# A change to a kernel

A Trainium2 kernel in raw Bass. Each change is traced through the code before it is run; then its result is given, and at the end why.

## The inputs

From the reference program:

~~~python
D_MODEL = 1024
BATCH = 1
SEQ = 256
DEPTH = 1
CHUNK = 64
Q_BLOCK = 128
MEM_LEN = 256
EPS = 1e-6
MLA_HEADS = 4
MLA_Q_RANK = 256
MLA_KV_RANK = 128
MLA_NOPE = 64
MLA_ROPE = 32
MLA_V = 128
ROPE_THETA = 10000.0
FOX_HEADS = 4
FOX_DIM = 64
CHK_HEADS = 4
CHK_DIM = 64
CHK_LEFT = 8
BAND = (CHK_LEFT + 1) * CHUNK
REL_MAX = 128
REL_SIZE = (CHUNK - 1) + REL_MAX + 1
A_WIDTH = MLA_HEADS * MLA_V
B_WIDTH = FOX_HEADS * FOX_DIM
C_WIDTH = CHK_HEADS * CHK_DIM
MIX_WIDTH = A_WIDTH + B_WIDTH + C_WIDTH
IN_SIZES = (MLA_Q_RANK, MLA_KV_RANK, MLA_ROPE,
            B_WIDTH, B_WIDTH, B_WIDTH, FOX_HEADS,
            C_WIDTH, C_WIDTH, C_WIDTH)
IN_WIDTH = sum(IN_SIZES)
IN_SPLIT_POINTS = tuple(int(v) for v in np.cumsum(IN_SIZES)[:-1])
CROSS_HEADS = 4
CROSS_DIM = 128
CROSS_WIDTH = CROSS_HEADS * CROSS_DIM
FFN_HIDDEN = ((-(-(8 * D_MODEL) // 3) + 255) // 256) * 256
DEPTH_2 = 2
N_EVEN = (DEPTH_2 + 1) // 2
N_ODD = DEPTH_2 // 2
GM_GROUPS = 4
GM_CH = D_MODEL // 8
def setup_inputs(seed=0):
    out = dict(first_inputs(seed))
    for name, value in second_inputs(seed + 1).items():
        if name != "x":
            out[name + "_2"] = value
    return out
def setup_inputs(seed=0):
    import zlib
    import numpy as np
    out = dict(_drawn_inputs(seed))
    spreads = {}
    factors = {'norm_cross': 8.0,
     'norm_mem': 6.01,
     'norm_mix_2': 5.898,
     'norm_ffn_2': 38.6,
     'ev_g_v_2': 41.723,
     'ev_b_s_2': 30.842,
     'ev_pool_scale_2': 22.169,
     'od_lam_q1_2': 64.0,
     'od_lam_k1_2': 64.0,
     'od_lam_q2_2': 131.375,
     'od_lam_k2_2': 7.397,
     'od_g_sub_2': 200.0,
     'final_norm_2': 22.5,
     'norm_ffn': 5.046}
    for name, (base, spread) in spreads.items():
        noise = np.random.default_rng([zlib.crc32(name.encode()), seed]).standard_normal(out[name].shape)
        drawn = base * np.exp(spread * noise) if base else spread * noise
        out[name] = jnp.asarray(drawn.astype(out[name].dtype))
    for name, factor in factors.items():
        out[name] = (out[name] * factor).astype(out[name].dtype)
    return out
~~~

## The kernel

This version passes the check below. Parts that the changes do not touch are left out, as marked.

~~~python
from contextlib import ExitStack
import numpy as np
import concourse.bass as bass
from concourse import mybir
P = 128
D = 1024
KT = D // P
T = 256
NB = T // P
EPS = 1e-6
NEG = -1e30
MLA_H, NOPE, ROPE, MLA_V = 4, 64, 32, 128
# ... lines 13 to 15 left out
HEADS8, TOPK, NKEYS = 8, 16, 128
SETS = 2 * HEADS8
TILES = NKEYS
# ... lines 19 to 29 left out
AX = mybir.AxisListType.X
SLOTS = 3
SLOT = 4096
E_SLOTS = 3
# ... lines 34 to 39 stand in the diff
                  ("norm_mem", 8), ("norm_ffn", 8), ("final_norm", 8), ("c", 8), ("ada_b", 96),
                  ("norm_mix_2", 16), ("norm_ffn_2", 16), ("g_v", 4), ("pool_scale", 4), ("b_s", 4),
                  ("g_sub", 1), ("final_norm_2", 8), ("f_bias", 4)):
    COLS[_name] = (_at, _n)
# ... lines 44 to 53 left out
    order += [("od", i) for i in range(6)] + [("odo", 0), ("odo", 1)] + [("pq", 1, i) for i in range(4)]
    return order
STREAM = _plan()
WIN = (0, 416, 928, 1188, 1700, 1956)
# ... lines 58 to 63 stand in the diff
        def sb(name, n, dt=F32):
            return ctx.enter_context(nc.sbuf_tensor(name, [P, n], dt))
        sems = {}
        def sem(name):
            if name not in sems:
                sems[name] = ctx.enter_context(nc.semaphore(name))
            return sems[name]
        shared = (("HN", NB * D), ("HT", KT * T), ("ring", SLOTS * SLOT),
                  ("arena", T * NKEYS))
        with ExitStack() as whole_floats:
            hn_flat, ht_flat, ring, arena = [whole_floats.enter_context(nc.sbuf_tensor(name, [P, n], F32))[:, :] for name, n in shared]
# ... lines 75 to 79 left out
        HN = hn_flat.rearrange("p (b n) -> p b n", b=NB)
        HT = ht_flat.rearrange("p (k t) -> p k t", k=KT)
        X = sb("X", NB * D)[:, :].rearrange("p (b n) -> p b n", b=NB)
        cols = sb("cols", NCOLS)
        ident = sb("ident", P)[:, :]
        iota = sb("iota", P)[:, :]
# ... lines 86 to 89 left out
        slots_t = sb("slots_t", 3 * T)[:, :].rearrange("p (a t) -> p a t", a=3)
        pos_i = sb("pos_i", NB, I32)
        ps = ctx.enter_context(nc.psum_tensor("ps", [P, 8, 512], F32))
# ... lines 93 to 98 left out
            def take(self, n, dt=None):
                a = arena[:, self.at:self.at + n]
                self.at += n
                assert self.at <= T * NKEYS, self.at
                return a if dt is None else a.bitcast(dt)
        def r3(a, n):
            return a.rearrange("p (a b) -> p a b", a=n)
# ... lines 106 to 166 left out
        dqk = three.take(2 * 2 * D).rearrange("p (a b n) -> p a b n", a=2, b=2)
        dq_t = r3(three.take(8 * T), 8)
        dk_t = r3(three.take(8 * T), 8)
        do = r3(three.take(2 * D), NB)
        dtmp = r3(three.take(2 * 512), 2)
        s_buf3 = three.take(2 * D).rearrange("p (u m k) -> p u m k", u=2, m=4)
        p_buf3 = three.take(2 * D).rearrange("p (u m k) -> p u m k", u=2, m=4)
# ... lines 174 to 179 stand in the diff
        top_v = ch.take(2 * SETS * TOPK).rearrange("p (a m k) -> p a m k", a=2, k=TOPK)
        top_i = ch.take(2 * SETS * TOPK, U32).rearrange("p (a m k) -> p a m k", a=2, k=TOPK)
        top_f = ch.take(2 * SETS * TOPK).rearrange("p (a m k) -> p a m k", a=2, k=TOPK)
        cand = r3(ch.take(SETS * CANDS), SETS)
        cw = r3(ch.take(SETS * CANDS), SETS)
        fin_v = r3(ch.take(2 * P), SETS)
        fin_p = ch.take(2 * P, U32)
        fin_ij = r3(ch.take(4 * P, U32), 2)
        fin_f = r3(ch.take(6 * P), 3)
        eq = ch.take(2 * 1024).rearrange("p (a n) -> p a n", a=2)
        chosen = ch.take(6 * P).rearrange("p (a b m) -> p a b m", a=3, b=2)
        chosen_h = chosen.rearrange("p a b (h k) -> p a h b k", h=8)
        gsum = ch.take(2 * 16).rearrange("p (a m) -> p a m", a=2)
# ... lines 193 to 199 stand in the diff
        fz = r3(small[:, 2:34], 4).rearrange("p a (b h) -> p a b h", b=2)
        mx = r3(sb("mx", 12)[:, :], 3)
        sums = r3(sb("sums", 12)[:, :], 3)
# ... lines 203 to 209 left out
        def norm(src, dst, segs, junk=None):
# ... lines 211 to 243 left out
        def unit_of(kind, b, g=0):
# ... lines 245 to 294 left out
        tile_no = {}
# ... lines 296 to 305 left out
        def wait_weights(eng, name):
            i = chunk_no[name]
            eng.wait_ge(sem(f"arrived{i % SLOTS}"), 16 * (i // SLOTS + 1))
# ... lines 309 to 314 left out
        def drained(ins, name):
            ins.then_inc(sem(f"drained{tile_no[name] % 8}"), 1)
        exp_u = r3(ring[:, 0:3 * D], E_SLOTS)
        exp_v = r3(ring[:, 3 * D:6 * D], E_SLOTS)
        exp_ul = r3(ring_r[:, 0:3 * D], E_SLOTS)
# ... lines 320 to 325 stand in the diff
        act_l = r3(hn_r[:, 0:512], 2)
        act_h = r3(hn_r[:, 512:1024], 2)
        g2_row = hn_flat[:, 1024:2048]
        hot = hn_flat.rearrange("p (u a t n) -> p u a t n", u=2, a=2, t=GROUP)
        NG = T // GROUP
        block = ctx.enter_context(nc.Block())
        @block.tensor
        def _(pe):
            def claim(name):
                i = len(tile_no)
                tile_no[name] = i
                if i >= 8:
                    pe.wait_ge(sem(f"drained{i % 8}"), i // 8)
                return ps[:, i % 8, :]
            def publish(ins, name):
                ins.then_inc(sem(f"filled{tile_no[name] % 8}"), 1)
                return sem(f"filled{tile_no[name] % 8}"), tile_no[name] // 8 + 1
# ... lines 343 to 372 left out
            def turn(norm, nk=KT):
# ... lines 374 to 440 left out
            pe.wait_ge(sem("made"), 3)
# ... lines 442 to 471 left out
            pe.wait_ge(sem("stored"), STORED["win"])
# ... lines 473 to 487 left out
            pe.wait_ge(sem("stored"), STORED["wcq"])
# ... lines 489 to 532 left out
            def experts(l):
                turn(f"peer_{l}")
                pe.wait_ge(sem("h_ready"), H_READY[f"peer_{l}"])
                for i in range(4):
                    name = ("pq", l, i)
                    wait_weights(pe, name)
                    for j in range(2):
                        h = 2 * i + j
                        turned(name, (name, j), HT, r3(weights(name), KT)[:, :, j * 256:(j + 1) * 256], 256)
                        pe.wait_ge(sem("keys_loaded"), 16 * (l + 1))
                        pe.wait_ge(sem("stored"), STORED[f"pq_{l}_{h}"])
                        t = claim((f"sc_{l}", h))
                        for s in range(2):
                            for b in range(NB):
# ... lines 547 to 552 stand in the diff
                    for a in range(3):
                        mm = pe.transpose(t[:, a * P:(a + 1) * P], chosen[:, a, b, :], ident)
# ... lines 555 to 573 stand in the diff
                    pe.wait_ge(sem(f"drained{bank}"), (len(tile_no) - 1 - bank) // 8 + 1)
                def expert_scores(j, ready):
                    pe.wait_ge(sem("expert_u"), ready)
                    for k in range(KT):
                        c = slice(k * P, (k + 1) * P)
                        mm = in_parts(ps[:, 4 + j % 2, 0:T], (exp_uh[:, j % 2, c], exp_ul[:, j % E_SLOTS, c]),
                                           (ht_high[:, k, :], ht_low[:, k, :]), k == 0, k == KT - 1)
                    mm.then_inc(sem("expert_scored"), 1)
                def expert_values(j, ready, first=False, last=False):
                    pe.wait_ge(sem("expert_gated"), ready)
                    pe.wait_ge(sem("expert_v"), ready)
                    for b in range(NB):
                        for half in range(2):
                            t, c = slice(b * P, (b + 1) * P), slice(half * 512, (half + 1) * 512)
                            mm = in_parts(ps[:, 2 * b + half, :], (act_h[:, j % 2, t], act_l[:, j % 2, t]),
                                               (exp_vh[:, j % 2, c], exp_vl[:, j % E_SLOTS, c]), first, last)
# ... lines 590 to 607 stand in the diff
            wait_weights(pe, ("ev", 0))
            turned(("ev", 0), ("ev", 0), HT, r3(weights(("ev", 0)), KT), 512)
            next_fold()
            for i in (1, 2):
                wait_weights(pe, ("ev", i))
                rows(("ev", i), ("ev", i), HT, r3(weights(("ev", i)), KT), 512)
# ... lines 614 to 616 left out
            pe.wait_ge(sem("stored"), STORED["ev"])
# ... lines 618 to 656 left out
            pe.wait_ge(sem("stored"), STORED["od"])
# ... lines 658 to 667 left out
        def _(act):
            own = [0]
            def step(ins):
                own[0] += 1
                ins.then_inc(sem("act_steps"), 1)
            def settle():
                act.wait_ge(sem("act_steps"), own[0])
# ... lines 675 to 695 left out
            def stored(name):
# ... lines 697 to 699 left out
                act.sem_inc(sem("stored"), 1)
# ... lines 701 to 729 left out
            act.wait_ge(sem("made"), 3)
# ... lines 731 to 763 left out
            for name, dst in (("mq_t", mq_t), ("mk_t", mk_t)):
                for b in range(NB):
                    put(dst[0:QK, :, b * P:(b + 1) * P], (name, b, 0), src=lambda t: r3(t[0:QK, :], 4))
                    i = tile_no[(name, b, 0)]
                    act.wait_ge(sem(f"drained{i % 8}"), i // 8 + 1)
                    act.sem_inc(sem("heads_turned"), 1)
# ... lines 770 to 780 left out
            for b in range(NB):
                put(cross_t[:, :, b * P:(b + 1) * P], ("cross_t", b, 0), src=lambda t: r3(t, 4))
                i = tile_no[("cross_t", b, 0)]
                act.wait_ge(sem(f"drained{i % 8}"), i // 8 + 1)
                act.sem_inc(sem("heads_turned"), 1)
            root("ffn", "wco")
            for i in range(FT // 2):
                if i >= 2:
                    act.wait_ge(sem("act_ready"), i - 1)
                put(silu_g[:, i % 2], (("gu", i), 0), ACT.Silu)
                t = tile_no[(("gu", i), 0)]
                act.wait_ge(sem(f"drained{t % 8}"), t // 8 + 1)
# ... lines 793 to 802 stand in the diff
                        h = 2 * i + j
                        put(pq_t[:, 2 * h:2 * h + 2].rearrange("p a t -> p (a t)"), ((("pq", l, i), j), 0))
# ... lines 805 to 828 stand in the diff
                put(ug_t[:, 2 * i:2 * i + 2].rearrange("p a t -> p (a t)"), (("ev", 0), i), ACT.Gelu)
            for b in range(NB):
                put(vg[:, b, :], (("ev", 1), b), ACT.Gelu)
            stored("vg")
# ... lines 833 to 836 left out
            for g in range(0, 4, 2):
                put(pl_t[:, g:g + 2].rearrange("p a t -> p (a t)"), ("pool", g))
                i = tile_no[("pool", g)]
                act.wait_ge(sem(f"drained{i % 8}"), i // 8 + 1)
                act.sem_inc(sem("pooled"), 1)
# ... lines 842 to 862 left out
            act.activation(lam2, lam2, ACT.Exp).then_inc(sem("lam_exp"), 1)
            for a, (name, dst) in enumerate((("dq_t", dq_t), ("dk_t", dk_t))):
                for b in range(NB):
                    for h in (0, 4):
                        put(dst[:, h:h + 4, b * P:(b + 1) * P], (name, b, h), src=lambda t: r3(t, 4))
                        i = tile_no[(name, b, h)]
                        act.wait_ge(sem(f"drained{i % 8}"), i // 8 + 1)
                        act.sem_inc(sem("heads_turned"), 1)
# ... lines 871 to 879 left out
        def _(dve):
            own = [0]
            def step(ins):
                own[0] += 1
                ins.then_inc(sem("dve_steps"), 1)
            def settle(but=0):
                if own[0] > but:
                    dve.wait_ge(sem("dve_steps"), own[0] - but)
# ... lines 888 to 913 left out
                    ins = dve.tensor_scalar(n["dst"](b)[:, lo:hi], n["src"](b)[:, lo:hi], r[:, i:i + 1], None, ALU.mult)
# ... lines 915 to 921 left out
            def gain(name, dst, g, shift=None, nk=KT):
                ins = None
                for b in range(NB):
                    for i in range(0, nk, 4):
                        j = min(i + 4, nk)
                        t = wait_tile(dve, (name, b, i))
                        if shift is None:
                            part = dst[:, i:j, b * P:(b + 1) * P]
                            ins = dve.tensor_tensor(part, r3(t[:, 0:(j - i) * P], j - i), bc(g[:, i:j], P), ALU.mult)
# ... lines 931 to 950 left out
            def add_to_x(tiles, row=None, norm=None):
                for n, ((b, half), name) in enumerate(tiles):
                    t = wait_tile(dve, name)
                    part = X[:, b, half * 512:(half + 1) * 512]
# ... lines 955 to 968 left out
            def soft(u):
                k = u["no"] % 3
                for half in range(2):
                    t = wait_tile(dve, ("s", u["no"], half))
                    dst = u["s"][:, 2 * half:2 * half + 2, :]
                    if u["mask"] is None:
                        ins = dve.tensor_scalar(dst, r3(t, 2), u["scale"], None, ALU.mult)
                    else:
# ... lines 977 to 980 left out
                        ins = dve.scalar_tensor_tensor(out=dst, in0=r3(t, 2), scalar=u["scale"], in1=mask, op0=ALU.mult, op1=ALU.add)
# ... lines 982 to 984 left out
            def weigh(u):
# ... lines 986 to 996 left out
                if u["kind"] in ("fox", "chk"):
                    dst = u["out"].rearrange("p (a b n) -> p b a n", a=2, b=2)
                    src = t[:, 0:n].rearrange("p (b a n) -> p b a n", a=2, b=2)
                    w = w.rearrange("p (b a) -> p b a", b=2).unsqueeze(3).to_broadcast([P, 2, 2, u["dv"]])
                else:
                    dst = r3(u["out"] if u["kind"] != "diff" else dtmp[:, k, :], 4)
                    src, w = r3(t[:, 0:n], 4), bc(w, u["dv"])
# ... lines 1004 to 1020 left out
            def modulation_sum():
# ... lines 1022 to 1029 left out
                for k in range(KT):
                    for h in range(2):
                        part, wk = acc[:, h * 256:(h + 1) * 256], w[:, k, h * 256:(h + 1) * 256]
                        if k == 0:
                            ins = dve.tensor_scalar(part, wk, cact[:, 0:1], None, ALU.mult)
                        else:
                            settle(1)
                            ins = dve.scalar_tensor_tensor(out=part, in0=wk, scalar=cact[:, k:k + 1], in1=part, op0=ALU.mult, op1=ALU.add)
# ... lines 1038 to 1041 left out
            def modulation_put():
# ... lines 1043 to 1045 left out
                at_ = 48 * l + 4 * j
# ... lines 1047 to 1066 left out
            dve.memset(ones, 1.0).then_inc(sem("made"), 1)
            dve.memset(eps, EPS).then_inc(sem("made"), 1)
            dve.memset(unit, 1.0).then_inc(sem("made"), 1)
# ... lines 1070 to 1080 left out
            dve.wait_ge(sem("stored"), STORED["pc"])
# ... lines 1082 to 1088 left out
            dve.wait_ge(sem("stored"), STORED["mla"])
# ... lines 1090 to 1132 left out
            for i in range(FT // 2):
                dve.wait_ge(sem("silu"), i + 1)
                t = wait_tile(dve, (("gu", i), 1))
                ins = dve.tensor_tensor(act_t[:, 2 * i:2 * i + 2, :], r3(silu_g[:, i % 2], 2), r3(t, 2), ALU.mult)
# ... lines 1137 to 1150 left out
            def end_rows(name, dst):
                dve.wait_ge(sem("normed"), NB * NORMS[name]["no"] + NB)
                for half in range(2):
                    t = wait_tile(dve, ("spread", name, 4 * half))
                    for b in range(NB):
                        ins = dve.tensor_tensor(dst[:, b, half * 512:(half + 1) * 512], HN[:, b, half * 512:(half + 1) * 512], t, ALU.mult)
# ... lines 1157 to 1162 left out
                dve.sem_inc(sem("x_ready"), NB)
            end_rows("end1", X)
            def experts(l):
# ... lines 1166 to 1186 left out
                for i in range(4):
                    m = slice(4 * i, 4 * i + 4)
                    for h in (2 * i, 2 * i + 1):
                        dve.wait_ge(sem("stored"), STORED[f"sc_{l}_{h}"])
# ... lines 1191 to 1207 left out
                    step(dve.tensor_copy(whole_p, p_))
                    settle(3)
                    step(dve.tensor_tensor(fin_v[:, m], fin_v[:, m], bc(gsum[:, 0, m], TOPK), ALU.subtract))
# ... lines 1211 to 1217 stand in the diff
                    step(dve.scalar_tensor_tensor(out=row, in0=whole_p, scalar=-64.0, in1=row, op0=ALU.add, op1=ALU.max))
                    settle()
                    step(dve.scalar_tensor_tensor(out=whole_p, in0=whole_p, scalar=16.0, in1=whole_p, op0=ALU.is_lt, op1=ALU.mult))
# ... lines 1221 to 1226 left out
                    for a in range(2):
                        e = eq[:, a].rearrange("p (m k n) -> p m k n", m=4, k=TOPK)
                        settle(1)
                        step(dve.tensor_tensor(e, e, top_f[:, a, m].unsqueeze(2).to_broadcast([P, 4, TOPK, TOPK]), ALU.mult))
                    for a in range(2):
                        settle(1 + a)
# ... lines 1233 to 1299 stand in the diff
                    if more_u:
                        dve.wait_ge(sem("split_steps"), at_(done + 2, 4))
                        low(ul, u, uh).then_inc(sem("expert_u"), 1)
                    dve.wait_ge(sem("split_steps"), at_(done + 2 + more_u, 4))
# ... lines 1304 to 1318 stand in the diff
                dve.wait_ge(sem("expert_used"), (l + 1) * (TILES + 1))
                for b in range(NB):
                    for half in range(2):
                        tmp = diag_3[:, half * 512:(half + 1) * 512]
                        settle()
                        step(dve.tensor_tensor(tmp, ps[:, 2 * b + half, :], g2_row[:, half * 512:(half + 1) * 512], ALU.mult))
                        settle()
                        part = X[:, b, half * 512:(half + 1) * 512]
                        step(dve.tensor_tensor(part, part, tmp, ALU.add))
                    settle()
                    dve.sem_inc(sem("x_ready"), 1)
# ... lines 1330 to 1341 left out
            dve.wait_ge(sem("stored"), STORED["vg"])
# ... lines 1343 to 1349 left out
            dve.sem_inc(sem("v_var"), 1)
# ... lines 1351 to 1356 left out
            dve.sem_inc(sem("spatial_in"), 1)
            for g in range(0, 4, 2):
                t = wait_tile(dve, ("mixed", g))
                drained(dve.tensor_tensor(HT[:, 4 + g:6 + g, :], r3(t, 2), bc(col("pool_scale", g, 2), T), ALU.mult), ("mixed", g))
            dve.wait_ge(sem("stored"), STORED["ev"])
            for b in range(NB):
                part = HT[:, 0:4, b * P:(b + 1) * P]
                t = wait_tile(dve, ("spatial", b))
                drained(dve.tensor_tensor(part, r3(t, 4), bc(col("g_v"), P), ALU.mult), ("spatial", b))
# ... lines 1366 to 1372 left out
            dve.wait_ge(sem("stored"), STORED["g1_0"])
# ... lines 1374 to 1424 left out
            for a in range(2):
                dve.wait_ge(sem("stored"), STORED[f"od{2 * a + 1}"])
# ... lines 1427 to 1433 left out
                dve.sem_inc(sem("roped"), 1)
# ... lines 1435 to 1439 left out
            dve.sem_inc(sem("y_ready"), 1)
# ... lines 1441 to 1443 left out
            dve.wait_ge(sem("stored"), STORED["g1_1"])
# ... lines 1445 to 1451 left out
        def _(sp):
            sp.dma_start(X.rearrange("p b n -> p (b n)"), d["x"]).then_inc(sem("x_loaded"), 16)
            sp.dma_start(cols[:, :], d["cols"]).then_inc(sem("consts"), 16)
            sp.dma_start(ident, d["perm"][:, 0:P]).then_inc(sem("consts"), 16)
            sp.dma_start(iota, d["perm"][:, P:2 * P]).then_inc(sem("consts"), 16)
            def load(i):
                name = STREAM[i]
                if i >= SLOTS:
                    s, v = released[STREAM[i - SLOTS]]
                    sp.wait_ge(s, v)
                sp.dma_start(weights(name), d["stream"][i, :, 0:SIZE.get(name, SLOT)]).then_inc(sem(f"arrived{i % SLOTS}"), 16)
            def load_experts(l):
                for j in range(SLOTS):
                    i = chunk_no[("pq", l, 3)] - j
# ... lines 1466 to 1489 stand in the diff
            load(0)
            sp.dma_start(mem.rearrange("p b n -> p (b n)"), d["mem"]).then_inc(sem("mem_loaded"), 16)
            load(1)
            sp.dma_start(arena[:, 0:3 * 2 * T], d["masks"]).then_inc(sem("masks"), 16)
            sp.dma_start(rot.rearrange("p b n -> p (b n)"), d["rot"]).then_inc(sem("masks"), 16)
            sp.dma_start(relb.rearrange("p b h k -> p (b h k)"), d["rel"]).then_inc(sem("masks"), 16)
            sp.dma_start(pos_i[:, :], d["pos"]).then_inc(sem("masks"), 16)
            for i in range(2, len(STREAM)):
                name = STREAM[i]
                if name == ("evs",):
                    sp.wait_ge(sem("x_ready"), X_READY["end1"])
                    sp.dma_start(pool_mat.rearrange("p s g t -> p (s g t)"), d["pool"]).then_inc(sem("pool_mat"), 16)
                    sp.dma_start(tri_2, d["masks"][:, 4 * T:4 * T + P]).then_inc(sem("pool_mat"), 16)
                if name == ("evs",):
                    load_keys(0)
                if name == ("od", SLOTS):
                    sp.wait_ge(sem("x_ready"), X_READY["peer_0"])
# ... lines 1507 to 1510 left out
                if name == ("pq", 0, 3):
                    sp.dma_start(causal_3.rearrange("p b k -> p (b k)"), d["masks"][:, 0:2 * T]).then_inc(sem("consts3"), 16)
                    sp.dma_start(inv_f, d["inv_f"]).then_inc(sem("consts3"), 16)
                    sp.dma_start(lam_in.rearrange("p a n -> p (a n)"), d["lam"]).then_inc(sem("consts3"), 16)
            sp.wait_ge(sem("x_ready"), X_READY["end2"])
            for b in range(NB):
                sp.dma_start(out[0, b * P:(b + 1) * P, :], HN[:, b, :]).then_inc(sem("written"), 16)
            sp.wait_ge(sem("written"), 16 * NB)
# ... lines 1519 to 1526 left out
def _layout(a):
# ... lines 1528 to 1532 left out
    for i, name in enumerate(STREAM):
        kind, j = name[0], name[1] if len(name) > 1 else 0
# ... lines 1535 to 1586 left out
    turns = (q.astype(f)[:, None] * inv[None, :]).astype(f)
# ... lines 1588 to 1620 left out
~~~

## The check

Each version is built for the chip and then run in the instruction-level simulator with its race detector on. The run must end, and the outputs must be finite and agree with the reference within bounds. A version can fail by a data race, a semaphore race, a deadlock, NaN or inf, wrong values, a read of memory that it has not written, or a refusal by the build. The simulator fills memory that was never written with NaN and refuses most reads of bytes that still belong to an earlier tile.

## Change 1, to the kernel above

~~~diff
--- before.py
+++ after.py
@@ -34,6 +34,10 @@
 STEP = 6
 CANDS = 16 + 7 * 8 + 8
 GROUP = 4
+P_SLOTS = 4
+CHOICE_TILES, GATE_TILES = 20, 12
+EARLY = CHOICE_TILES + GATE_TILES
+LATE = TILES - EARLY
 COLS = {}
 _at = 0
 for _name, _n in (("norm_mix", 8), ("q_norm", 2), ("kv_norm", 1), ("out_norm", 8), ("norm_cross", 8),
@@ -58,6 +62,10 @@
 IN_PARTS = [("od", i) for i in range(1, 6)]
 SIZE = {("mla",): 2 * 384 + 768, ("evs",): 1024, ("down", 5): 2048}
 SIZE |= {("win", i): KT * (WIN[i + 1] - WIN[i]) for i in range(5)}
+def gate_steps(g):
+    every = range(GATE_TILES * KT * g // (T // GROUP), GATE_TILES * KT * (g + 1) // (T // GROUP))
+    return [(CHOICE_TILES + n, [s % KT for s in every if s // KT == n]) for n in sorted({s // KT for s in every})]
+VALUES = [*range(CHOICE_TILES, EARLY), *range(CHOICE_TILES), *range(EARLY, TILES)]
 def program(nc, d, out):
     ctx = ExitStack()
     with ctx:
@@ -174,6 +182,8 @@
         pt_buf3 = three.take(2 * D).rearrange("p (u m a q) -> p u m a q", u=2, m=4, a=2)
         diag_3 = three.take(D)
         ch = Region()
+        early = r3(ch.take(CHOICE_TILES * T), CHOICE_TILES)
+        early_t = early.rearrange("p i t -> p t i")
         pq_t = r3(ch.take(SETS * T), SETS)
         sc = ch.take(2 * SETS * P).rearrange("p (s b n) -> p s b n", b=2, s=SETS)
         sw = ch.take(2 * SETS * P).rearrange("p (s b n) -> p s b n", b=2, s=SETS)
@@ -193,7 +203,7 @@
         keys_at = T * NKEYS - SETS * NKEYS
         keys_t = r3(arena[:, keys_at:], SETS)
         assert max(two.at, three.at, ch.at) <= keys_at
-        gates = arena[:, :].rearrange("p (t i) -> p t i", i=NKEYS)
+        gates = arena[:, CHOICE_TILES * T:].rearrange("p (t i) -> p t i", i=TILES - CHOICE_TILES)
         ones = sb("ones", P)[:, :]
         eps = small[:, 0:1]
         unit = small[:, 1:2]
@@ -320,6 +330,8 @@
         exp_vl = r3(ring_r[:, 3 * D:6 * D], E_SLOTS)
         exp_uh = r3(ring_r[:, 6 * D:8 * D], 2)
         exp_vh = r3(ring_r[:, 8 * D:10 * D], 2)
+        meanwhile = r3(ring[:, 0:3 * D], GATE_TILES)
+        pre_u = r3(ring[:, 6 * D:10 * D], P_SLOTS)
         ht_high = r3(ring_r[:, 10 * D:12 * D], KT)
         ht_low = r3(ht_r, KT)
         act_e = r3(hn_flat[:, 0:512], 2)
@@ -547,6 +559,20 @@
                                 mm = pe.matmul(t[:, (2 * s + b) * P:(2 * s + b + 1) * P], pq_t[:, 2 * h + s, b * P:(b + 1) * P],
                                                keys_t[:, 2 * h + s, :], start=True, stop=True)
                         publish(mm, (f"sc_{l}", h))
+                for bank in range(8):
+                    pe.wait_ge(sem(f"drained{bank}"), (len(tile_no) - 1 - bank) // 8 + 1)
+                def early_scores(n, steps):
+                    if 0 in steps:
+                        pe.wait_ge(sem(f"early_u{n % P_SLOTS}_arrived"), 16 * (l * EARLY // P_SLOTS + n // P_SLOTS + 1))
+                        if n >= 2:
+                            pe.wait_ge(sem("early_kept"), l * EARLY + n - 1)
+                    for k in steps:
+                        mm = pe.matmul(ps[:, 4 + n % 2, 0:T], pre_u[:, n % P_SLOTS, k * P:(k + 1) * P], HT[:, k, :],
+                                       start=(k == 0), stop=(k == KT - 1))
+                    if KT - 1 in steps:
+                        mm.then_inc(sem("expert_scored"), 1)
+                for n in range(CHOICE_TILES):
+                    early_scores(n, range(KT))
                 pe.wait_ge(sem("chosen"), l + 1)
                 for b in range(NB):
                     t = claim((f"slots_{l}", b))
@@ -555,19 +581,19 @@
                     publish(mm, (f"slots_{l}", b))
                 for bank in range(8):
                     pe.wait_ge(sem(f"drained{bank}"), (len(tile_no) - 1 - bank) // 8 + 1)
-                def gate_products(u, ready, stored):
-                    pe.wait_ge(sem("hot"), ready)
-                    if stored is not None:
-                        pe.wait_ge(sem("gates_stored"), stored)
+                def gate_products(g):
+                    u = g % 2
+                    pe.wait_ge(sem("hot"), l * NG + g + 1)
+                    if g >= 2:
+                        pe.wait_ge(sem("gates_kept"), l * NG + g - 1)
                     for t in range(GROUP):
                         mm = pe.matmul(ps[:, 6 + u, t * P:(t + 1) * P], hot[:, u, 1, t, :], hot[:, u, 0, t, :],
                                        start=True, stop=True)
                     mm.then_inc(sem("gates_made"), 1)
-                for u in range(2):
-                    gate_products(u, l * NG + u + 1, None)
-                with pe.Fori(1, NG // 2) as i:
-                    for u in range(2):
-                        gate_products(u, i * 2 + (l * NG + u + 1), i * 2 + (l * NG + u - 1))
+                for g in range(NG):
+                    gate_products(g)
+                    for n, steps in gate_steps(g):
+                        early_scores(n, steps)
                 spread(f"g2_{l}", hn_flat)
                 pe.wait_ge(sem("g2_row"), l + 1)
                 for bank in range(8):
@@ -590,18 +616,19 @@
                     mm.then_inc(sem("expert_used"), 1)
                 base = l * TILES
                 pe.wait_ge(sem("ht_split"), l + 1)
-                pe.sem_inc(sem("expert_used"), 1)
-                for n in range(2):
-                    expert_scores(n, base + n + 1)
-                expert_values(0, base + 1, first=True)
-                turns = (TILES - 2) // STEP - 1
+                for n in range(EARLY - 1):
+                    expert_values(n, base + n + 1, first=(n == 0))
+                expert_scores(EARLY, l * LATE + 1)
+                expert_values(EARLY - 1, base + EARLY)
+                turns = (LATE - 2) // STEP
                 with pe.Fori(0, turns) as i:
-                    for j in range(1, STEP + 1):
-                        expert_scores(j + 1, i * STEP + (base + j + 2))
-                        expert_values(j, i * STEP + (base + j + 1))
-                for n in range(turns * STEP + 1, TILES):
+                    for j in range(STEP):
+                        n = EARLY + j
+                        expert_scores(n + 1, i * STEP + (l * LATE + j + 2))
+                        expert_values(n, i * STEP + (base + n + 1))
+                for n in range(EARLY + turns * STEP, TILES):
                     if n + 1 < TILES:
-                        expert_scores(n + 1, base + n + 2)
+                        expert_scores(n + 1, l * LATE + n + 2 - EARLY)
                     expert_values(n, base + n + 1, last=(n == TILES - 1))
             turn("mix_0")
             pe.wait_ge(sem("h_ready"), H_READY["mix_0"])
@@ -793,10 +820,6 @@
                 act.sem_inc(sem("silu"), 1)
             root("end1", "down")
             def experts(l):
-                def gate_exp(i):
-                    act.wait_ge(sem("gate_in"), 4 * l + i + 1)
-                    act.activation(chosen_h[:, 2, 2 * i:2 * i + 2], fin_v[:, 4 * i:4 * i + 4].rearrange("p (h b) k -> p h b k", b=NB), ACT.Exp)\
-                       .then_inc(sem("gate_exp"), 1)
                 root(f"peer_{l}", f"mix_{l}")
                 for i in range(4):
                     for j in range(2):
@@ -805,24 +828,30 @@
                         stored(f"pq_{l}_{h}")
                         put(sc[:, 2 * h:2 * h + 2].rearrange("p s b n -> p (s b n)"), (f"sc_{l}", h))
                         stored(f"sc_{l}_{h}")
-                    if i:
-                        gate_exp(i - 1)
-                gate_exp(3)
+                def keep_scores(n):
+                    act.wait_ge(sem("expert_scored"), l * TILES + n + 1)
+                    dst = early[:, n] if n < CHOICE_TILES else meanwhile[:, n - CHOICE_TILES]
+                    act.activation(dst, ps[:, 4 + n % 2, 0:T], ACT.Gelu).then_inc(sem("early_kept"), 1)
+                for n in range(CHOICE_TILES):
+                    keep_scores(n)
+                act.wait_ge(sem("gate_in"), l + 1)
+                act.activation(chosen_h[:, 2], fin_v.rearrange("p (h b) k -> p h b k", b=NB), ACT.Exp).then_inc(sem("gate_exp"), 1)
                 act.wait_ge(sem("slots"), 2 * l + 2)
-                def keep_gates(u, made, at_):
-                    act.wait_ge(sem("gates_made"), made)
-                    act.activation(arena[:, bass.ds(at_, GROUP * P)], ps[:, 6 + u, :], ACT.Copy).then_inc(sem("gates_stored"), 1)
-                with act.Fori(0, NG // 2) as i:
-                    for u in range(2):
-                        keep_gates(u, i * 2 + (l * NG + u + 1), i * (2 * GROUP * P) + u * GROUP * P)
+                for g in range(NG):
+                    act.wait_ge(sem("gates_made"), l * NG + g + 1)
+                    act.activation(gates[:, g * GROUP:(g + 1) * GROUP, :], r3(ps[:, 6 + g % 2, :], GROUP)[:, :, CHOICE_TILES:], ACT.Copy)\
+                       .then_inc(sem("gates_stored"), 1)
+                    for n, steps in gate_steps(g):
+                        if KT - 1 in steps:
+                            keep_scores(n)
                 for i in range(0, 8, 4):
                     put(g2_row[:, i * P:(i + 4) * P], ("spread", f"g2_{l}", i))
                 i = tile_no[("spread", f"g2_{l}", 4)]
                 act.wait_ge(sem(f"drained{i % 8}"), i // 8 + 1)
                 act.sem_inc(sem("g2_row"), 1)
-                with act.Fori(0, TILES // 2) as i:
+                with act.Fori(0, LATE // 2) as i:
                     for a in range(2):
-                        act.wait_ge(sem("expert_scored"), i * 2 + (l * TILES + a + 1))
+                        act.wait_ge(sem("expert_scored"), i * 2 + (l * TILES + EARLY + a + 1))
                         act.activation(act_e[:, a, :], ps[:, 4 + a, 0:T], ACT.Gelu).then_inc(sem("expert_act"), 1)
             root("mix_0", "end1")
             for i in range(2):
@@ -1211,7 +1240,8 @@
                     settle(1)
                     step(dve.tensor_copy(fin_f[:, 0:2, q], fin_ij[:, :, q]))
                     settle()
-                    dve.sem_inc(sem("gate_in"), 1)
+                    if i == 3:
+                        dve.sem_inc(sem("gate_in"), 1)
                     step(dve.tensor_scalar(row, row, -1.0, 0.0, ALU.add, ALU.max))
                     step(dve.scalar_tensor_tensor(out=column, in0=whole_p, scalar=72.0, in1=column, op0=ALU.is_lt, op1=ALU.mult))
                     settle(1)
@@ -1233,67 +1263,107 @@
                         picked = eq[:, a].rearrange("p (h b k n) -> p h b k n", h=2, b=NB, n=TOPK)
                         for b in range(NB):
                             step(dve.tensor_reduce(chosen_h[:, a, 2 * i:2 * i + 2, b], picked[:, :, b], AX, ALU.add))
-                    dve.wait_ge(sem("gate_exp"), 4 * l + i + 1)
-                    gate = chosen_h[:, 2, 2 * i:2 * i + 2]
-                    step(dve.tensor_reduce(gsum[:, 1, m].rearrange("p (h b) -> p h b", b=NB), gate, AX, ALU.add))
-                    settle()
-                    step(dve.reciprocal(gsum[:, 0, m], gsum[:, 1, m]))
-                    settle()
-                    step(dve.tensor_tensor(gate, gate, gsum[:, 0, m].rearrange("p (h b) -> p h b", b=NB).unsqueeze(3).to_broadcast([P, 2, NB, TOPK]), ALU.mult))
-                    settle()
+                dve.wait_ge(sem("gate_exp"), l + 1)
+                gate = chosen_h[:, 2]
+                step(dve.tensor_reduce(gsum[:, 1].rearrange("p (h b) -> p h b", b=NB), gate, AX, ALU.add))
+                settle()
+                step(dve.reciprocal(gsum[:, 0], gsum[:, 1]))
+                settle()
+                step(dve.tensor_tensor(gate, gate, gsum[:, 0].rearrange("p (h b) -> p h b", b=NB).unsqueeze(3).to_broadcast([P, 8, NB, TOPK]), ALU.mult))
+                settle()
                 dve.sem_inc(sem("chosen"), 1)
                 for b in range(NB):
                     t = wait_tile(dve, (f"slots_{l}", b))
                     drained(dve.tensor_copy(slots_t[:, :, b * P:(b + 1) * P], r3(t[:, 0:3 * P], 3)), (f"slots_{l}", b))
                     wait_own_tile((f"slots_{l}", b))
                     dve.sem_inc(sem("slots"), 1)
-                def one_hots(u, at_):
-                    rows_of = slots_t[:, 0, bass.ds(at_, GROUP)].unsqueeze(2).to_broadcast([P, GROUP, P])
+                def one_hots(g):
+                    u, at_ = g % 2, g * GROUP
+                    if g >= 2:
+                        dve.wait_ge(sem("gates_made"), l * NG + g - 1)
+                    rows_of = slots_t[:, 0, at_:at_ + GROUP].unsqueeze(2).to_broadcast([P, GROUP, P])
                     dve.tensor_tensor(hot[:, u, 0], iota.unsqueeze(1).to_broadcast([P, GROUP, P]), rows_of, ALU.is_equal)
                     for t in range(GROUP):
-                        ins = dve.tensor_scalar(hot[:, u, 1, t, :], iota, slots_t[:, 1, bass.ds(at_ + t, 1)],
-                                                slots_t[:, 2, bass.ds(at_ + t, 1)], ALU.is_equal, ALU.mult)
+                        ins = dve.tensor_scalar(hot[:, u, 1, t, :], iota, slots_t[:, 1, at_ + t:at_ + t + 1],
+                                                slots_t[:, 2, at_ + t:at_ + t + 1], ALU.is_equal, ALU.mult)
                     ins.then_inc(sem("hot"), 1)
-                for u in range(2):
-                    one_hots(u, u * GROUP)
-                with dve.Fori(1, NG // 2) as i:
-                    for u in range(2):
-                        dve.wait_ge(sem("gates_made"), i * 2 + (l * NG + u - 1))
-                        one_hots(u, i * (2 * GROUP) + u * GROUP)
-                dve.wait_ge(sem("gates_stored"), (l + 1) * NG)
+                def gate_early(g):
+                    dve.wait_ge(sem("gates_stored"), l * NG + g + 1)
+                    if g == 0:
+                        dve.wait_ge(sem("early_kept"), l * EARLY + CHOICE_TILES)
+                    part = early_t[:, g * GROUP:(g + 1) * GROUP, :]
+                    dve.tensor_tensor(part, r3(ps[:, 6 + g % 2, :], GROUP)[:, :, 0:CHOICE_TILES], part, ALU.mult).then_inc(sem("gates_kept"), 1)
+                for g in range(NG):
+                    one_hots(g)
+                    if g >= 2:
+                        gate_early(g - 2)
+                for g in (NG - 2, NG - 1):
+                    gate_early(g)
                 diagonal(f"g2_{l}", hn_flat, mod(l, 5))
                 def high(dst, src):
                     return dve.tensor_copy(dst, src)
                 def low(dst, src, h):
                     return dve.tensor_tensor(dst, src, h.bitcast(F32), ALU.subtract)
-                def arrived(kind, n, turn=None):
-                    s = n % E_SLOTS
-                    count = 16 * (l * len(range(s, TILES, E_SLOTS)) + n // E_SLOTS + 1)
-                    dve.wait_ge(sem(f"expert_{kind}{s}_arrived"), count if turn is None else turn * (16 * STEP // E_SLOTS) + count)
-                settle()
+                settle()
+                dve.wait_ge(sem("early_kept"), (l + 1) * EARLY)
                 step(high(ht_high, HT))
                 settle()
                 low(ht_low, HT, ht_high).then_inc(sem("ht_split"), 1)
-                for n in range(2):
-                    arrived("u", n)
-                    step(high(exp_uh[:, n], exp_u[:, n]))
+                base = l * TILES
+                base_v = l * (TILES + 1)
+                def u_arrived(n, turn=None):
+                    count = 16 * (l * LATE // E_SLOTS + (n - EARLY) // E_SLOTS + 1)
+                    dve.wait_ge(sem(f"expert_u{n % E_SLOTS}_arrived"), count if turn is None else turn * (16 * STEP // E_SLOTS) + count)
+                def v_arrived(n, turn=None):
+                    count = 16 * (l * len(range(n % E_SLOTS, TILES, E_SLOTS)) + n // E_SLOTS + 1)
+                    dve.wait_ge(sem(f"expert_v{n % E_SLOTS}_arrived"), count if turn is None else turn * (16 * STEP // E_SLOTS) + count)
+                def early_expert(n):
+                    if n < GATE_TILES:
+                        ins = dve.tensor_tensor(act_e[:, n % 2], meanwhile[:, n], gates[:, :, n], ALU.mult)
+                        step(ins)
+                        x = act_e[:, n % 2]
+                        settle()
+                    else:
+                        x = early[:, n - GATE_TILES]
+                    step(high(act_h[:, n % 2], x))
+                    u = n + 2
+                    if u >= EARLY:
+                        u_arrived(u)
+                        step(high(exp_uh[:, u % 2], exp_u[:, u % E_SLOTS]))
+                        settle(1)
+                        step(low(act_l[:, n % 2], x, act_h[:, n % 2]))
+                        settle(1)
+                        low(exp_ul[:, u % E_SLOTS], exp_u[:, u % E_SLOTS], exp_uh[:, u % 2]).then_inc(sem("expert_u"), 1)
+                    else:
+                        settle()
+                        step(low(act_l[:, n % 2], x, act_h[:, n % 2]))
+                    v = n + 1
+                    v_arrived(v)
+                    dve.wait_ge(sem("expert_used"), base_v + n + 1)
+                    step(high(exp_vh[:, v % 2], exp_v[:, v % E_SLOTS]))
+                    settle(1)
+                    dve.sem_inc(sem("expert_gated"), 1)
+                    if n == GATE_TILES - 1:
+                        dve.sem_inc(sem("early_read"), 1)
                     settle()
-                    low(exp_ul[:, n], exp_u[:, n], exp_uh[:, n]).then_inc(sem("expert_u"), 1)
-                arrived("v", 0)
+                    low(exp_vl[:, v % E_SLOTS], exp_v[:, v % E_SLOTS], exp_vh[:, v % 2]).then_inc(sem("expert_v"), 1)
+                v_arrived(0)
                 step(high(exp_vh[:, 0], exp_v[:, 0]))
                 settle()
                 low(exp_vl[:, 0], exp_v[:, 0], exp_vh[:, 0]).then_inc(sem("expert_v"), 1)
+                for n in range(EARLY):
+                    early_expert(n)
                 def expert(j, turn=None, more_u=True, more_v=True):
                     def at_(n, each=1):
                         return n if turn is None else turn * (STEP * each) + n
-                    n = at_(j)
-                    done = split_base + 4 * j
-                    dve.wait_ge(sem("expert_act"), at_(l * TILES + j + 1))
-                    g = gates[:, :, bass.ds(n, 1)].rearrange("p t o -> p (t o)") if turn is not None else gates[:, :, j]
+                    n = at_(j - CHOICE_TILES)
+                    done = split_base + 4 * (j - EARLY)
+                    dve.wait_ge(sem("expert_act"), at_(l * LATE + j - EARLY + 1))
+                    g = gates[:, :, bass.ds(n, 1)].rearrange("p t o -> p (t o)") if turn is not None else gates[:, :, n]
                     dve.tensor_tensor(act_e[:, j % 2], act_e[:, j % 2], g, ALU.mult).then_inc(sem("split_steps"), 1)
                     if more_u:
                         u, ul, uh = exp_u[:, (j + 2) % E_SLOTS], exp_ul[:, (j + 2) % E_SLOTS], exp_uh[:, j % 2]
-                        arrived("u", j + 2, turn)
+                        u_arrived(j + 2, turn)
                         high(uh, u).then_inc(sem("split_steps"), 1)
                     dve.wait_ge(sem("split_steps"), at_(done + 1, 4))
                     high(act_h[:, j % 2], act_e[:, j % 2]).then_inc(sem("split_steps"), 1)
@@ -1304,15 +1374,18 @@
                     low(act_l[:, j % 2], act_e[:, j % 2], act_h[:, j % 2]).then_inc(sem("expert_gated"), 1)
                     if more_v:
                         v, vl, vh = exp_v[:, (j + 1) % E_SLOTS], exp_vl[:, (j + 1) % E_SLOTS], exp_vh[:, (j + 1) % 2]
-                        arrived("v", j + 1, turn)
-                        dve.wait_ge(sem("expert_used"), at_(l * (TILES + 1) + j + 1))
+                        v_arrived(j + 1, turn)
+                        dve.wait_ge(sem("expert_used"), at_(base_v + j + 1))
                         high(vh, v).then_inc(sem("split_steps"), 1)
                         dve.wait_ge(sem("split_steps"), at_(done + 3 + more_u, 4))
                         low(vl, v, vh).then_inc(sem("expert_v"), 1)
-                split_base = l * (4 * TILES - 3)
-                with dve.Fori(0, (TILES - 2) // STEP) as i:
+                split_base = l * (4 * LATE - 3)
+                turns = (LATE - 2) // STEP
+                with dve.Fori(0, turns) as i:
                     for j in range(STEP):
-                        expert(j, i)
+                        expert(EARLY + j, i)
+                for j in range(EARLY + turns * STEP, TILES - 2):
+                    expert(j)
                 expert(TILES - 2, more_u=False)
                 split_base -= 1
                 expert(TILES - 1, more_u=False, more_v=False)
@@ -1466,24 +1539,43 @@
                     s, v = released[STREAM[i]]
                     sp.wait_ge(s, v)
                 base = l * TILES
-                def fetch(s, src_u, src_v, scored=None, used=None):
-                    if scored is not None:
-                        sp.wait_ge(sem("expert_scored"), scored)
-                    sp.dma_start(exp_u[:, s, :], src_u).then_inc(sem(f"expert_u{s}_arrived"), 16)
-                    if used is not None:
-                        sp.wait_ge(sem("expert_used"), used)
-                    sp.dma_start(exp_v[:, s, :], src_v).then_inc(sem(f"expert_v{s}_arrived"), 16)
+                base_v = l * (TILES + 1)
                 u, v = d["experts_u"][l], d["experts_v"][l]
+                def fetch_early(n):
+                    if n >= P_SLOTS:
+                        sp.wait_ge(sem("expert_scored"), base + n - P_SLOTS + 1)
+                    sp.dma_start(pre_u[:, n % P_SLOTS], u[n]).then_inc(sem(f"early_u{n % P_SLOTS}_arrived"), 16)
+                def fetch_u(s, src, free=None):
+                    if free is not None:
+                        sp.wait_ge(sem("expert_scored"), free)
+                    sp.dma_start(exp_u[:, s, :], src).then_inc(sem(f"expert_u{s}_arrived"), 16)
+                def fetch_v(s, src, free=None):
+                    if free is not None:
+                        sp.wait_ge(sem("expert_used"), free)
+                    sp.dma_start(exp_v[:, s, :], src).then_inc(sem(f"expert_v{s}_arrived"), 16)
+                for n in range(P_SLOTS):
+                    fetch_early(n)
                 for n in range(E_SLOTS):
-                    fetch(n, u[n], v[n])
-                turns = (TILES - E_SLOTS) // E_SLOTS
-                with sp.Fori(0, turns) as i:
-                    for s in range(E_SLOTS):
-                        at_ = bass.ds(i * E_SLOTS + (E_SLOTS + s), 1)
-                        fetch(s, u[at_].rearrange("o p n -> (o p) n"), v[at_].rearrange("o p n -> (o p) n"),
-                              i * E_SLOTS + (base + s + 1), i * E_SLOTS + (base + l + s + 2))
-                for n in range((turns + 1) * E_SLOTS, TILES):
-                    fetch(n % E_SLOTS, u[n], v[n], base + n - 2, base + l + n - 1)
+                    fetch_v(n, v[VALUES[n]])
+                for n in range(P_SLOTS, EARLY):
+                    fetch_early(n)
+                for n in range(E_SLOTS, EARLY):
+                    fetch_v(n % E_SLOTS, v[VALUES[n]], base_v + n - E_SLOTS + 2)
+                    if n == GATE_TILES + E_SLOTS:
+                        sp.wait_ge(sem("early_read"), l + 1)
+                        for j in range(EARLY, EARLY + E_SLOTS):
+                            fetch_u(j % E_SLOTS, u[j])
+                turns = LATE // STEP - 1
+                for n in range(EARLY, EARLY + STEP):
+                    if n >= EARLY + E_SLOTS:
+                        fetch_u(n % E_SLOTS, u[n], base + n - E_SLOTS + 1)
+                    fetch_v(n % E_SLOTS, v[n], base_v + n - E_SLOTS + 2)
+                with sp.Fori(1, turns + 1) as i:
+                    for j in range(STEP):
+                        n, s = EARLY + j, (EARLY + j) % E_SLOTS
+                        at_ = bass.ds(i * STEP + n, 1)
+                        fetch_u(s, u[at_].rearrange("o p n -> (o p) n"), i * STEP + (base + n - E_SLOTS + 1))
+                        fetch_v(s, v[at_].rearrange("o p n -> (o p) n"), i * STEP + (base_v + n - E_SLOTS + 2))
                 sp.wait_ge(sem("expert_used"), (l + 1) * (TILES + 1))
             def load_keys(l):
                 sp.dma_start(keys_t.rearrange("p s n -> p (s n)"), d["keys"][l]).then_inc(sem("keys_loaded"), 16)
~~~

### Trace

1. Inventory, in diff order.
- Constants: `CHOICE_TILES, GATE_TILES = 20, 12`, `EARLY` = 32, `LATE` = 96, `P_SLOTS` = 4; `gate_steps` and `VALUES`.
- Arena: `early` (20 x 256 floats) heads `ch`; `gates` becomes `arena[:, 5120:]` with 108 columns per token.
- Ring: `meanwhile` on 0:3D, `pre_u` on 6D:10D.
- PE: `early_scores` into banks 4/5, `gate_products(g)` into banks 6/7, a new expert prologue and loop; `pe.sem_inc(sem("expert_used"), 1)` is removed.
- ACT: `keep_scores`, one whole `Exp`, gate copies of columns 20 and up, a loop over 96 tiles.
- DVE: one `gate_in`, one normalisation, `gate_early`, `early_expert`, re-based counts.
- SP: `fetch_early`, `fetch_u`, `fetch_v`, semaphores `early_u{0..3}_arrived`, `early_read`.

2. Does the arena hold it? `ch` takes 5120 + 4096 + 4096 + 4096 + 3 x 512 + 2 x 1280 + 256 + 256 + 512 + 768 + 2048 + 768 + 32 = 26144 floats. `keys_at` is 32768 - 2048 = 30720. It fits. `gates` has 32768 - 5120 = 27648 = 256 x 108 floats, and the source `[:, :, CHOICE_TILES:]` of a 4 x 128 view is 4 x 108, so the shapes agree. `early` is disjoint from `pq_t`, `sc` and `keys_t`.

3. Ring overlap. `meanwhile` is 3 x 1024 = 12 x 256 floats over `exp_u`. The first late u fetches sit behind `sp.wait_ge(sem("early_read"), l + 1)`, which DVE raises in `early_expert(11)` after its last read of `meanwhile`. `exp_v` on 3D:6D does not meet `pre_u` on 6D:10D. `pre_u` does share bytes with `exp_uh`/`exp_vh`; DVE splits start after `dve.wait_ge(sem("early_kept"), (l + 1) * EARLY)`, and each kept score follows its `expert_scored`, so the PE reads of `pre_u` are over. The first fetches follow the `released` waits on the last chunks.

4. Early scores, layer 0. n=0 waits `early_u0_arrived` >= 16 and n=4 waits >= 32. SP fetches n=4 after `expert_scored` >= 1, which n=0 gives. n=2 reuses bank 4 after `early_kept` >= 1. n=19 waits `early_kept` >= 18. All eight banks are drained before n=0. Could `claim` of a slots tile hit bank 4 or 5 while ACT still reads n=18 or 19? PE waits `chosen`; that needs `gate_exp`, which ACT issues after the twentieth `keep_scores`, and the Trainium skill's TensorE page calls ACT's queue strict FIFO. Ordered.

5. Gate loop. `gate_steps(0)` covers step 0, `gate_steps(1)` steps 1 and 2, `gate_steps(63)` steps 94 and 95, which end tile 31. PE g=2 waits `hot` >= 3 and `gates_kept` >= 1. DVE's `one_hots(2)` waits `gates_made` >= 1; then `gate_early(0)` waits `gates_stored` >= 1 and `early_kept` >= 20, both available. Its read of bank 6 follows ACT's read, and PE rewrites bank 6 only after `gates_kept`. ACT handles score tiles in the same order as PE. At g=63 DVE waits `gates_made` >= 62, then runs `gate_early` 61, 62, 63. No cycle here. `gate_early` takes one PSUM and one SBUF tensor input, which is legal for VectorE.

6. Transition. SP has issued all early u tiles and v tiles 0, 1, 2 before its first `expert_used` wait. DVE raises `ht_split`, waits for v slot 0, and raises `expert_v` to 1. PE passes `ht_split` >= 1 and goes straight to `expert_values(0, 1, first=True)`.

7. Removed increment. Who now supplies the first count of `expert_used`? The old PE code ran `pe.sem_inc(sem("expert_used"), 1)` before any values. DVE's old wait for tile j was `l * (TILES + 1) + j + 1`, met at j=0 by that seed. The new DVE code keeps this numbering: `base_v = l * (TILES + 1)` and `dve.wait_ge(sem("expert_used"), base_v + n + 1)`. In the new PE section between `ht_split` and the first `expert_values` there is nothing. The new ACT, DVE and SP hunks only wait on this semaphore or leave it alone. The remaining increment is `mm.then_inc(sem("expert_used"), 1)` at the end of `expert_values`.

8. Run n=0, l=0. DVE in `early_expert(0)` multiplies `meanwhile[:, 0]`, writes `act_h` and `act_l`, passes `v_arrived(1)` (16), then waits `expert_used` >= 1. Its `dve.sem_inc(sem("expert_gated"), 1)` stands after that wait. PE in `expert_values(0)` waits `expert_gated` >= 1 before its matmuls, and only their last one raises `expert_used`. Value 0 on both semaphores: DVE waits for PE and PE waits for DVE.

9. Can something else break the cycle? SP, at n=3, waits `expert_used` >= 0 + 3 - 3 + 2 = 2, so it too is stuck. ACT waits `expert_scored` >= 33, which needs `expert_scores(32)`, behind 31 calls of `expert_values` on PE. Another supply of `expert_gated` exists only in `expert(j)`, after all `early_expert` calls. Could an increment lie in the omitted lines? The expert-phase sections of PE, DVE, ACT and SP around this point are printed. The old accounting of one seed plus 128 values matched `(l + 1) * (TILES + 1)` = 129 exactly, without another source.

10. The closing count says the same: 128 increments per layer against waits of 129 by SP and DVE. A mid-run check with n=31: DVE would wait for 32 while PE has finished at most values 0 to 30, so 31. The off-by-one is constant, not confined to the start.

11. Remaining places. Late u counts: slot 2 first serves tile 32, count 16; with 96/3 = 32 loads per slot in each layer the base is consistent. The PE loop runs (96 - 2)//6 = 15 turns, covering 32..121, then the tail 122..127. DVE's Fori covers the same 15 turns, then tiles 122 to 125, 126 and 127. SP's peeled 32..37 and 15 turns reach 127. The value order is consistent: `VALUES` puts 20..31 first, matching `meanwhile`, then 0..19, matching `early`.

12. Weighing. Nothing traced before `early_expert(0)` shows a race or an unwritten read. The missing seed of `expert_used` stops PE, DVE and SP on every schedule in the first expert layer. The forecast is a hang at DVE's wait for `expert_used` >= 1 against PE's wait for `expert_gated` >= 1.

Verdict before the run: it deadlocks (chance of passing: 3 in 100).

### Result

The version failed with a data race.

~~~text
RaceCondition: Single-core race (core 0)
WRITE(HN) without proper synchronization with prior op READ(HN) which is PE instruction #1933, but this WRITE is only synchronized with PE instructions through #1932.
Prior Instruction I-2516 :  PE Matmult wait:S[drained3]>=24 out=[dt.float32@ps_set+1536:[[4096, 128], [1, 128]]] in=[dt.float32@HN_set:[[2048, 128], [1, 128]], dt.float32@ones_set:[[128, 128], [1, 128]]] start_tensor_calc=True stop_tensor_calc=True tile_size=(128, 128) tile_position=(0, 0) 
Current Instruction I-9907 : DVE TensorTensor out=[dt.float32@HN_set:[[2048, 128], [1, 256]]] in=[dt.float32@ring_set:[[12288, 128], [1, 256]], dt.float32@arena_set+5120:[[32768, 128], [108, 256]]] op=AluOpType.mult  update:S[dve_steps]++1
~~~

## Why change 1 failed

Another version passed the same check. Against the failing version:

~~~diff
--- before.py
+++ after.py
@@ -594,6 +594,7 @@
                     gate_products(g)
                     for n, steps in gate_steps(g):
                         early_scores(n, steps)
+                pe.wait_ge(sem("early_kept"), (l + 1) * EARLY)
                 spread(f"g2_{l}", hn_flat)
                 pe.wait_ge(sem("g2_row"), l + 1)
                 for bank in range(8):
@@ -616,6 +617,7 @@
                     mm.then_inc(sem("expert_used"), 1)
                 base = l * TILES
                 pe.wait_ge(sem("ht_split"), l + 1)
+                pe.sem_inc(sem("expert_used"), 1)
                 for n in range(EARLY - 1):
                     expert_values(n, base + n + 1, first=(n == 0))
                 expert_scores(EARLY, l * LATE + 1)
@@ -1331,26 +1333,25 @@
                         u_arrived(u)
                         step(high(exp_uh[:, u % 2], exp_u[:, u % E_SLOTS]))
                         settle(1)
-                        step(low(act_l[:, n % 2], x, act_h[:, n % 2]))
-                        settle(1)
-                        low(exp_ul[:, u % E_SLOTS], exp_u[:, u % E_SLOTS], exp_uh[:, u % 2]).then_inc(sem("expert_u"), 1)
                     else:
                         settle()
-                        step(low(act_l[:, n % 2], x, act_h[:, n % 2]))
+                    low(act_l[:, n % 2], x, act_h[:, n % 2]).then_inc(sem("expert_gated"), 1)
+                    if n == GATE_TILES - 1:
+                        dve.sem_inc(sem("early_read"), 1)
+                    if u >= EARLY:
+                        settle()
+                        low(exp_ul[:, u % E_SLOTS], exp_u[:, u % E_SLOTS], exp_uh[:, u % 2]).then_inc(sem("expert_u"), 1)
                     v = n + 1
                     v_arrived(v)
                     dve.wait_ge(sem("expert_used"), base_v + n + 1)
                     step(high(exp_vh[:, v % 2], exp_v[:, v % E_SLOTS]))
-                    settle(1)
-                    dve.sem_inc(sem("expert_gated"), 1)
-                    if n == GATE_TILES - 1:
-                        dve.sem_inc(sem("early_read"), 1)
                     settle()
                     low(exp_vl[:, v % E_SLOTS], exp_v[:, v % E_SLOTS], exp_vh[:, v % 2]).then_inc(sem("expert_v"), 1)
                 v_arrived(0)
                 step(high(exp_vh[:, 0], exp_v[:, 0]))
                 settle()
                 low(exp_vl[:, 0], exp_v[:, 0], exp_vh[:, 0]).then_inc(sem("expert_v"), 1)
+                dve.wait_ge(sem("g2_row"), l + 1)
                 for n in range(EARLY):
                     early_expert(n)
                 def expert(j, turn=None, more_u=True, more_v=True):
~~~

The rule, from the message: a write must be ordered after earlier reads of the same bytes. `act_e = r3(hn_flat[:, 0:512], 2)` shares HN with the diagonal that `spread(f"g2_{l}", hn_flat)` reads. PE #1933 is such a matmul: 128 columns at HN+0 against `ones`.

DVE reaches `early_expert(0)` and writes `act_e[:, 0]` from `meanwhile[:, 0]` and `gates[:, :, 0]`; the message's ring+0 and arena+5120 with stride 108 match. Its last tie to PE is `early_kept` at `(l + 1) * EARLY`, which leads back to the last `expert_scored`, likely PE #1932, just before the spread. `ht_split` runs from DVE to PE and gives DVE nothing.

In the kernel before the change PE issued expert scores only after `g2_row`, and both the ACT write of `act_e` and DVE's work after `expert_act` hung on those scores.

`dve.wait_ge(sem("g2_row"), l + 1)` cures it: ACT raises that count only after copying both spread tiles out. A chip is exposed too. The Trainium skill's overview calls unsynchronised concurrent access a real hazard, and a late spread would read gated scores instead of the diagonal. DVE's long split of HT makes that unlikely in time, but nothing orders it (not run).

The trace in hindsight. Step 8 named DVE's multiply of `meanwhile[:, 0]` but not its destination `act_e`, and never asked who last read those HN bytes. Step 6 went to `ht_split` without visiting `spread(f"g2_{l}", hn_flat)`. Step 12 weighed races only before `early_expert(0)`, not at its first write, and so forecast a hang. The printed alias of `act_e` and the spread's argument, together with the absence of any DVE wait on `g2_row`, showed it; the multiply stands ahead of the `expert_used` wait, so the race is met first.

The hang of steps 7 to 10 follows from the code as a second fault, though not run: one seed is missing, and 128 increments meet waits for 129. The passing version restores the seed and raises `expert_gated` before the wait, so it lacks this fault.

No step checked the spread's PSUM banks. The message's matmul writes bank 3, and the next tile would take bank 4, already ordered through `gates_kept`. A spread landing on bank 5 could meet ACT's read of tile 31; the new PE wait on `early_kept` closes that.

To carry over. When work that used to follow a chain of semaphores is moved ahead of it, list every alias of the buffer it first writes, and find a wait on the writing engine that follows the last read by each other engine.
